# A change to a kernel

A Trainium2 kernel in Tile. Each change is traced through the code before it is run; then its result is given, and at the end why.

## The inputs

From the reference program:

~~~python
D_MODEL = 1024
BATCH = 1
SEQ = 1024
DEPTH = 2
DEC_BATCH = 8
DEC_SEQ = 1
PAST_LEN = 8192
PAGE_SIZE = 128
H_RET = 4
RET_DK = 128
RET_DV = 128
RET_W = H_RET * RET_DV
RET_CHUNK = 128
GM_GROUPS = 4
GM_CH = 128
GM_W = GM_GROUPS * GM_CH
GMLP_CHUNK = 128
MIX_W = RET_W + GM_W
IN_W = 4 * RET_W + 2 * GM_W
D_FF = 2048
CONV_W = 3
ROPE_BASE = 10000.0
EPS = 1e-6
kernel_name = "hybrid_retention_gmlp_convffn_step"
_drawn_inputs = setup_inputs
def setup_inputs(seed: int = 0) -> dict:
    key = jax.random.key(seed)
    ks = jax.random.split(key, 24)
    def nrm(k, shape, s):
        return jax.random.normal(k, shape, jnp.float32) * s
    D = D_MODEL
    return {
        "x_prompt": nrm(ks[0], (BATCH, SEQ, D), 1.0),
        "x_sample": nrm(ks[1], (DEC_BATCH, DEC_SEQ, D), 1.0),
        "state_ret": nrm(ks[2], (DEPTH, DEC_BATCH, H_RET, RET_DK, RET_DV), 0.5),
        "state_conv": nrm(ks[3], (DEPTH, DEC_BATCH, CONV_W - 1, 2 * D_FF), 1.0),
        "c_prompt": nrm(ks[4], (BATCH, D), 1.0),
        "c_sample": nrm(ks[5], (DEC_BATCH, D), 1.0),
        "w_ada": nrm(ks[6], (DEPTH, D, 6 * D), D ** -0.5),
        "b_ada": nrm(ks[7], (DEPTH, 6 * D), 0.01),
        "g_mix": 1.0 + nrm(ks[8], (DEPTH, D), 0.01),
        "w_in": nrm(ks[9], (DEPTH, D, IN_W), D ** -0.5),
        "ret_gn_gain": 1.0 + nrm(ks[10], (DEPTH, RET_W), 0.01),
        "gmlp_ln_gain": 1.0 + nrm(ks[11], (DEPTH, GM_W), 0.01),
        "w_s": nrm(ks[12], (DEPTH, GM_GROUPS, GMLP_CHUNK, GMLP_CHUNK), GMLP_CHUNK ** -0.5),
        "b_s": 1.0 + nrm(ks[13], (DEPTH, GM_GROUPS, GMLP_CHUNK), 0.1),
        "w_out": nrm(ks[14], (DEPTH, MIX_W, D), MIX_W ** -0.5),
        "g_ffn": 1.0 + nrm(ks[15], (DEPTH, D), 0.01),
        "w_up": nrm(ks[16], (DEPTH, D, 2 * D_FF), D ** -0.5),
        "conv_w": nrm(ks[17], (DEPTH, CONV_W, 2 * D_FF), CONV_W ** -0.5),
        "conv_b": nrm(ks[18], (DEPTH, 2 * D_FF), 0.01),
        "w_down": nrm(ks[19], (DEPTH, D_FF, D), D_FF ** -0.5),
        "g_final": 1.0 + nrm(ks[20], (D,), 0.01),
    }
def setup_inputs(seed=0):
    import zlib
    import numpy as np
    out = dict(_drawn_inputs(seed))
    spreads = {}
    factors = {'g_mix': 5.33,
     'ret_gn_gain': 8.0,
     'gmlp_ln_gain': 5.633,
     'g_ffn': 5.493,
     'conv_b': 7.856,
     'g_final': 5.91}
    for name, (base, spread) in spreads.items():
        noise = np.random.default_rng([zlib.crc32(name.encode()), seed]).standard_normal(out[name].shape)
        drawn = base * np.exp(spread * noise) if base else spread * noise
        out[name] = __import__('jax').numpy.asarray(drawn.astype(out[name].dtype))
    for name, factor in factors.items():
        out[name] = (out[name] * factor).astype(out[name].dtype)
    return out
~~~

## The kernel

This version passes the check below. Parts that the changes do not touch are left out, as marked.

~~~python
from contextlib import ExitStack
import concourse.bass as bass
import concourse.tile as tile
from concourse import mybir
from concourse._compat import with_exitstack
F32 = mybir.dt.float32
F32R = mybir.dt.float32r
I32 = mybir.dt.int32
ACTF = mybir.ActivationFunctionType
ALU = mybir.AluOpType
AX = mybir.AxisListType
DEPTH = 2
D = 1024
SEQ = 1024
NB = 8
T = SEQ + NB
CW = 344
NC3 = 3
KT = 8
DFF = 2048
EPS = 1e-6
PAST = 8192
SLOT = T + 2
NSLOT = 23
QW = CW // 4
RS = 64.0 / 9.0
GAMMA = [1.0 - 2.0 ** (-5.0 - h) for h in range(4)]
P_GMIX, P_GFFN, P_GN, P_LN, P_CW, P_CB, P_ADA, P_W00, P_B0, NPAR = 0, 8, 16, 20, 24, 120, 152, 200, 204, 208
OUT_GROUPS = ((0, 1, 4), (5, 2), (3, 6, 7))
DOWN_GROUPS = ((0, 1), (2, 3), (4, 5), (6, 7), (8, 9, 10), (11, 12), (13, 14, 15))
DOWN_AFTER = {2: 0, 4: 1, 6: 2, 8: 3, 11: 4, 15: 5}
GROUPS3 = ((0, 1, 2), (3, 4, 5), (6, 7))
ORDER = (2, 0, 1)
RAW = 2
BUDGET = 2
ADA = (1, 0, 2, 3, 4, 5)
KB = 1.31
class Task:
    def __init__(self, gen, after, prio):
        self.gen, self.after, self.prio = gen, after, prio
        self.ready, self.done = 0, False
class Side:
    def __init__(self):
        self.q, self.now = [], 0
    def add(self, gen, after=(), prio=1):
        t = Task(gen, tuple(after), prio)
        i = 0
        while i < len(self.q) and self.q[i].prio <= prio:
            i += 1
        self.q.insert(i, t)
        return t
    def tick(self, us):
        self.now += us
        n = BUDGET
        for t in list(self.q):
            if t.ready <= self.now and all(a.done for a in t.after):
                try:
                    t.ready = self.now + (next(t.gen) or 1.0)
                except StopIteration:
                    t.done = True
                    self.q.remove(t)
                n -= 1
                if not n:
                    break
    def drain(self, *tasks):
        while not all(t.done for t in tasks):
            self.tick(0.5)
@with_exitstack
# ... lines 69 to 73 left out
):
    nc = tc.nc
    cp = ctx.enter_context(tc.tile_pool(name="const", bufs=1))
    lp = ctx.enter_context(tc.tile_pool(name="layer", bufs=1))
    tp = ctx.enter_context(tc.tile_pool(name="slots", bufs=NSLOT))
    sp = ctx.enter_context(tc.tile_pool(name="small", bufs=2))
    pb = ctx.enter_context(tc.tile_pool(name="pbank", bufs=8, space=bass.MemoryType.PSUM))
    dp = ctx.enter_context(tc.tile_pool(name="dram", bufs=2, space=bass.MemoryType.DRAM))
    side = Side()
    count = [0]
    def slot(name, dt=F32):
        count[0] += 1
        return tp.tile([128, SLOT], dt, tag="t", name=f"{name}_{count[0]}")
    def bank(name):
        count[0] += 1
        return pb.tile([128, 512], F32, tag="bank", name=f"{name}_{count[0]}")
    def big():
        return bank("big")
    def sps():
        return bank("side")
    def small(shape, name, bufs=2):
        count[0] += 1
        return sp.tile(shape, F32, tag=name, name=f"{name}_{count[0]}", bufs=bufs)
    def v3(t, off=0):
        return t[:, off:off + T].rearrange("p (c n) -> p c n", c=NC3)
    ident = cp.tile([128, 128], F32, name="ident")
    ones_m = cp.tile([128, 32], F32, name="ones_m")
    qms = [cp.tile([128, 8, 32], F32, name=f"qm{i}") for i in range(1)]
    tri = cp.tile([128, 128], F32, name="tri")
    dec = cp.tile([128, 16], F32, name="dec")
    pars = cp.tile([128, DEPTH, NPAR], F32, name="pars")
    gf = cp.tile([128, 8], F32, name="gf")
    X = cp.tile([128, KT, T], F32, name="X")
    XS = cp.tile([128, KT, NB], F32, name="XS")
    ACS = cp.tile([128, KT, NB], F32, name="ACS")
    Hh = cp.tile([128, KT, T + 2], F32R, name="Hh")
    Hl = cp.tile([128, KT, T + 2], F32R, name="Hl")
    Hhf = Hh.bitcast(F32)
    vrows = cp.tile([128, DEPTH, 4, NB], F32, name="vrows")
    craw = slot("craw")[:, 0:256].rearrange("p (k b) -> p k b", k=KT)
    scond = cp.tile([128, KT, 32], F32, name="scond")
    pieces, units = [], []
    for l in range(DEPTH):
        def add(*aps):
            pieces.extend(aps)
            units.append(len(aps))
        def head(h):
            return [w_in[l, m] for m in (8 + h, 4 + h, h, 12 + h)]
        def group(g):
            return [w_in[l, 20 + g], w_in[l, 16 + g]]
        def rows(w, groups):
            o = 0
            for g in groups:
                yield [w[l, o + i] for i in range(len(g))]
                o += len(g)
        out, down = list(rows(w_out, OUT_GROUPS)), list(rows(w_down, DOWN_GROUPS))
        h0 = head(0)
        add(*h0[0:2])
# ... lines 132 to 138 left out
        for p in range(16):
            if p == 0:
                add(w_up[l, 0], w_up[l, 16])
            else:
                add(w_up[l, p])
                add(w_up[l, 16 + p])
# ... lines 145 to 147 left out
    def split(t, n):
        hi, lo = slot("hi", F32R), slot("lo", F32R)
        nc.scalar.activation(out=hi[:, 0:n], in_=t[:, 0:n], func=ACTF.Copy)
        nc.vector.tensor_tensor(out=lo[:, 0:n], in0=t[:, 0:n], in1=hi.bitcast(F32)[:, 0:n], op=ALU.subtract)
        return hi, lo
    class Weights:
        def __init__(self):
            self.raw, self.split = {}, {}
            self.issued = self.started = self.done = self.n = self.unit = 0
        def issue(self, upto):
            while self.issued < min(upto, len(pieces)):
                t = slot("raw")
                nc.sync.dma_start(out=t[:, 0:1024], in_=pieces[self.issued])
                self.raw[self.issued] = t
                self.issued += 1
        def high(self):
            i = self.started
            self.issue(i + 1)
            hi = slot("hi", F32R)
            nc.scalar.activation(out=hi[:, 0:1024], in_=self.raw[i][:, 0:1024], func=ACTF.Copy)
            self.split[i] = [hi]
            self.started += 1
            self.issue(self.started + RAW)
        def low(self):
            i = self.done
            lo = slot("lo", F32R)
            nc.vector.tensor_tensor(
                out=lo[:, 0:1024], in0=self.raw.pop(i)[:, 0:1024], in1=self.split[i][0].bitcast(F32)[:, 0:1024],
                op=ALU.subtract)
            self.split[i].append(lo)
            self.done += 1
        def prepare(self):
            if self.started == self.done:
                self.high()
            self.low()
        def ahead(self):
            if self.done < self.started:
                self.low()
            if self.unit < len(units) and self.started < min(self.n + units[self.unit], len(pieces)):
                self.high()
        def get(self, lazy=0):
            k = units[self.unit]
            while self.done < self.n + k - lazy:
                self.prepare()
            r = range(self.n, self.n + k)
            self.n += k
            self.unit += 1
            return r
        def __getitem__(self, i):
            while self.done <= i:
                self.prepare()
            return self.split[i]
        def tile(self, unit, t):
            hi, lo = self[unit[t // 8]]
            c = (t % 8) * 128
            return hi[:, c:c + 128], lo[:, c:c + 128]
    W = Weights()
    def mm3(out, whi, wlo, rhi, rlo, start, stop):
        nc.tensor.matmul(out, whi, rhi, start=start, stop=False)
        nc.tensor.matmul(out, whi, rlo, start=False, stop=False)
        nc.tensor.matmul(out, wlo, rhi, start=False, stop=stop)
    def chunk(c, last=0):
        n = CW + (last if c == NC3 - 1 else 0)
        return n, slice(c * CW, c * CW + n)
    def cols(c):
        return slice(c * CW, (c + 1) * CW)
    def unit(evac, R):
        u = W.get()
        a, b = None, small([128, 1], "wb", 4)
        for c in range(NC3):
            n, s = chunk(c, 2)
            ps = big()
            for k in range(KT):
                hi, lo = W.tile(u, k)
                mm3(ps[:, 0:n], hi, lo, Hh[:, k, s], Hl[:, k, s], k == 0, k == KT - 1)
                i = c * KT + k + 1
                if i in (3, 8, 21):
                    W.ahead()
                if i % 3 == 0 and i < NC3 * KT:
                    side.tick(KB)
            if c == 0:
                a = slot("row")
# ... lines 230 to 232 left out
        evac((a, b))
        side.tick(KB)
    def joint(evacs, norms, order, ready, R):
        u = W.get()
        ab = [(slot("row"), small([128, 1], "wb", 4)) for _ in evacs]
        for o, c in enumerate(order):
            n, s = chunk(c, 2)
            for i, (a, b) in enumerate(ab):
                ready(c, i)
                ps = big()
                for k in range(KT):
                    hi, lo = W.tile(u, i * 8 + k)
                    mm3(ps[:, 0:n], hi, lo, Hh[:, k, s], Hl[:, k, s], k == 0, k == KT - 1)
                    side.tick(KB / 3)
                nc.scalar.activation(out=a[:, cols(c)], in_=ps[:, 0:CW], func=ACTF.Copy)
                if c == NC3 - 1:
                    nc.scalar.activation(out=b, in_=ps[:, CW:CW + 1], func=ACTF.Copy)
                if (o, i) in ((1, 1), (2, 0)):
                    W.ahead()
        side.drain(*norms)
        for e, (a, b) in zip(evacs, ab):
            nc.vector.tensor_tensor(out=a[:, 0:T], in0=a[:, 0:T], in1=R[:, 0:T], op=ALU.mult)
            e((a, b))
    def partial(acts, gt, first):
        u = W.get(lazy=1)
        K = len(acts)
        for m in range(KT):
            i = 0
            for c in range(NC3):
                ps = big()
                for k, (ah, al) in enumerate(acts):
                    hi, lo = W.tile(u, m * K + k)
                    mm3(ps[:, 0:CW], hi, lo, ah[:, cols(c)], al[:, cols(c)], k == 0, k == K - 1)
                    i += 1
                    if i % 3 == 0 and i < NC3 * K:
                        side.tick(KB)
                x = X[:, m, cols(c)]
                nc.vector.scalar_tensor_tensor(
                    out=x, in0=ps[:, 0:CW], scalar=gt[:, m, 0:1], in1=x, op0=ALU.mult, op1=ALU.add)
            if first:
                nc.vector.tensor_copy(ACS[:, m], ps[:, CW - NB:CW])
            else:
                nc.vector.tensor_tensor(out=ACS[:, m], in0=ps[:, CW - NB:CW], in1=ACS[:, m], op=ALU.add)
            if m < 2 and W.done < u[-1] + 1:
                W.prepare()
            elif m >= 3:
                W.ahead()
            side.tick(KB)
    def rsqrt(x, y, t):
        tt, stt = nc.vector.tensor_tensor, nc.vector.scalar_tensor_tensor
        nc.vector.tensor_scalar(
            out=y.bitcast(I32), in0=x.bitcast(I32), scalar1=-0.5, scalar2=float(0x5F1FFFF9),
            op0=ALU.mult, op1=ALU.add)
        tt(out=t, in0=y, in1=y, op=ALU.mult)
        stt(out=t, in0=t, scalar=-0.703952253, in1=x, op0=ALU.mult, op1=ALU.mult)
        stt(out=y, in0=t, scalar=0.703952253 * 2.38924456, in1=y, op0=ALU.add, op1=ALU.mult)
        tt(out=t, in0=y, in1=y, op=ALU.mult)
        tt(out=t, in0=t, in1=x, op=ALU.mult)
        stt(out=t, in0=t, scalar=-10.0 / 3.0, in1=t, op0=ALU.add, op1=ALU.mult)
        stt(out=y, in0=t, scalar=5.0, in1=y, op0=ALU.add, op1=ALU.mult)
    def squares(c, ms, hold, add=True):
        n = CW if c < 2 else CW - NB
        t = v3(slot("sq"))
        o, x = t[:, 0:len(ms), 0:n], X[:, ms[0]:ms[-1] + 1, c * CW:c * CW + n]
        nc.scalar.activation(out=o, in_=x, func=ACTF.Square)
        hold.append(t)
        if add and len(hold) == 2:
            a, b = hold
            nc.vector.tensor_tensor(out=a[:, :, 0:n], in0=a[:, :, 0:n], in1=b[:, :, 0:n], op=ALU.add)
    def add_squares(c, hold, gate=None):
        n = CW if c < 2 else CW - NB
        a, _, d = hold
        tt = nc.vector.tensor_tensor
        tt(out=a[:, 0:2, 0:n], in0=a[:, 0:2, 0:n], in1=d[:, 0:2, 0:n], op=ALU.add)
        if c == 2:
            if gate is not None:
                g = small([128, KT, NB], "gs")
                tt(out=g, in0=ACS, in1=gate[:, :, 1:9], op=ALU.mult)
                tt(out=XS, in0=XS, in1=g, op=ALU.add)
            q = small([128, KT, NB], "gs")
            nc.scalar.activation(out=q, in_=XS, func=ACTF.Square)
            for j, ms in enumerate(((0, 1, 2), (3, 4, 5), (6, 7))):
# ... lines 315 to 317 left out
    def inv_rms(rows):
        ps = sps()
        for i, a in enumerate(rows):
            for j in range(4):
                nc.tensor.matmul(
                    ps[32 * j:32 * j + 32, 0:QW], ones_m, a[:, j * QW:(j + 1) * QW], start=(i == 0),
                    stop=(i == len(rows) - 1), tile_position=(0, 32 * j))
        w = small([128, 3, QW], "rw", 1)
        nc.vector.tensor_scalar(
            out=w[:, 0], in0=ps[:, 0:QW], scalar1=EPS * RS, scalar2=None, op0=ALU.add)
        rsqrt(w[:, 0], w[:, 1], w[:, 2])
        return w[:, 1]
    def spread(w, js=range(4)):
        r = sps()
        for j in js:
            nc.tensor.matmul(
                r[:, j * QW:(j + 1) * QW], ident[:, 32 * j:32 * j + 1].to_broadcast([128, 128]), w,
                start=True, stop=True)
        return r
    def to_dram(w):
        rd = dp.tile([4, QW], F32, tag="rd", name=f"rd{count[0]}")
        nc.gpsimd.dma_start(out=rd, in_=w[0:128:32])
        return rd
    def from_dram(o, rd):
        nc.sync.dma_start(out=o, in_=rd.rearrange("j n -> (j n)")[0:o.shape[1]].partition_broadcast(128))
    def columns(B):
        b, t = B[:, :, 0:1].to_broadcast([128, KT, 2]), slice(T, T + 2)
        nc.scalar.activation(out=Hh[:, :, t], in_=b, func=ACTF.Copy)
        nc.vector.tensor_tensor(out=Hl[:, :, t], in0=b, in1=Hhf[:, :, t], op=ALU.subtract)
    def scaled(c, ms, A, late):
        n = CW if c < 2 else CW - NB
        s = slice(c * CW, c * CW + n)
        for m in ms:
            a, x = A[:, m, 0:1], X[:, m, s]
            nc.scalar.activation(out=Hh[:, m, s], in_=x, func=ACTF.Copy, scale=a)
            late.append(lambda x=x, a=a, m=m: nc.vector.scalar_tensor_tensor(
                out=Hl[:, m, s], in0=x, scalar=a, in1=Hhf[:, m, s], op0=ALU.mult, op1=ALU.subtract))
    def norm(c, hold, R, A, B, gate=None, dma=True, wait=0):
        n = CW if c < 2 else CW - NB
        if wait:
            yield wait
        rows = add_squares(c, hold, gate)
        yield 5 if wait else 4
        w = inv_rms(rows)
        yield 4
        if dma:
            rd = to_dram(w)
        if c == 2 or not dma:
            r = spread(w, (3,) if dma else range(4))
        yield 1
        o = R[:, c * CW:c * CW + n]
        if dma:
            from_dram(o, rd)
        else:
            nc.scalar.activation(out=o, in_=r[:, 0:n], func=ACTF.Copy)
        if c == 2:
            q = small([128, KT, NB], "gs")
            ss = slice(SEQ, T)
            rb = r[:, CW - NB:CW].unsqueeze(1).to_broadcast([128, KT, NB])
            nc.vector.tensor_tensor(out=q, in0=XS, in1=rb, op=ALU.mult)
            nc.vector.tensor_tensor(out=q, in0=q, in1=A[:, :, 1:9], op=ALU.mult)
            nc.vector.tensor_tensor(out=q, in0=q, in1=B[:, :, 1:9], op=ALU.add)
            nc.scalar.activation(out=Hh[:, :, ss], in_=q, func=ACTF.Copy)
            nc.vector.tensor_tensor(out=Hl[:, :, ss], in0=q, in1=Hhf[:, :, ss], op=ALU.subtract)
    def norm_out(c, hold, xg, g, out, gate=None):
        n = CW if c < 2 else CW - NB
        s = slice(c * CW, c * CW + n)
        last = c == ORDER[-1]
        if last:
            rows = [t[:, j] for t, ms in zip(hold, GROUPS3) for j in range(len(ms))]
        else:
            rows = add_squares(c, hold, gate)
            yield 4
        w = inv_rms(rows)
        yield 3.5
        r = spread(w)
        rs = slot("rs")[:, 0:CW]
        nc.scalar.activation(out=rs, in_=r[:, 0:CW], func=ACTF.Copy)
        for ms in GROUPS3:
            if ms[0] == 0:
                t = xg
                for j, m in enumerate(ms):
                    nc.gpsimd.tensor_tensor(out=t[:, j, 0:n], in0=t[:, j, 0:n], in1=rs[:, 0:n], op=ALU.mult)
            else:
                t = v3(slot("nt"))
                for j, m in enumerate(ms):
                    nc.vector.scalar_tensor_tensor(
                        out=t[:, j, 0:n], in0=X[:, m, s], scalar=g[:, m:m + 1], in1=r[:, 0:n],
                        op0=ALU.mult, op1=ALU.mult)
            q = nc.scalar if last and ms[0] == 0 else nc.sync
            q.dma_start(out=out[:, ms[0]:ms[-1] + 1, s], in_=t[:, 0:len(ms), 0:n])
            if ms[0] == 0 and c == 2:
                q = small([128, KT, NB], "gs")
                rb = r[:, CW - NB:CW].unsqueeze(1).to_broadcast([128, KT, NB])
                nc.vector.tensor_tensor(out=q, in0=XS, in1=rb, op=ALU.mult)
                nc.gpsimd.tensor_tensor(
                    out=q, in0=q, in1=g.unsqueeze(2).to_broadcast([128, KT, NB]), op=ALU.mult)
                nc.sync.dma_start(out=out[:, :, SEQ:T], in_=q)
            if not last:
                yield 1
    def rows_scale():
        R = slot("R")
        nc.gpsimd.memset(R[:, SEQ:T], 1.0)
        return R
    def final_partial(acts, gt, A, B=None, out=None):
        u = W.get(lazy=1)
        K = len(acts)
        norms = []
        R = None
        if out is None:
            R = rows_scale()
            columns(B)
        for o, c in enumerate(ORDER):
            n = CW if c < 2 else CW - NB
            s = slice(c * CW, (c + 1) * CW)
            hold, late = [], []
            for ms in GROUPS3:
                pss = {}
                mk = [(m, k) for m in ms for k in range(K)]
                if o == 0 and ms[0] == 0:
                    mk.sort(key=lambda q: q[1])
                for i, (m, k) in enumerate(mk):
                    hi, lo = W.tile(u, m * K + k)
                    if k == 0:
                        pss[m] = big()
                    ps = pss[m]
                    mm3(ps[:, 0:CW], hi, lo, acts[k][0][:, s], acts[k][1][:, s], k == 0, k == K - 1)
                    if k == K - 1:
                        xs = X[:, m, c * CW:c * CW + n]
                        nc.vector.scalar_tensor_tensor(
                            out=xs, in0=ps[:, 0:n], scalar=gt[:, m, 0:1], in1=xs, op0=ALU.mult, op1=ALU.add)
                        if c == 2:
                            nc.vector.tensor_tensor(out=ACS[:, m], in0=ps[:, n:CW], in1=ACS[:, m], op=ALU.add)
                    if i % K == K - 1 and i < len(mk) - 1:
                        side.tick(K * KB / 3)
                while late:
                    late.pop(0)()
                if out is None:
                    scaled(c, ms, A, late)
                squares(c, ms, hold, out is None or o < 2)
                if o == 0 and ms[0] == 0:
                    W[u[-1]]
                if o >= 1 and out is None:
                    W.ahead()
                side.tick(K * KB / 3)
            while late:
                late.pop(0)()
            gate = gt if c == 2 else None
            if out is not None:
                xg = v3(slot("xg"))
                for j, m in enumerate(GROUPS3[0]):
                    nc.scalar.activation(
                        out=xg[:, j, 0:n], in_=X[:, m, c * CW:c * CW + n], func=ACTF.Copy, scale=A[:, m:m + 1])
            norms.append(side.add(
                norm(c, hold, R, A, B, gate, wait=(0, 9, 5)[o]) if out is None else norm_out(c, hold, xg, A, out, gate),
                after=norms[-1:] if out is None and o < 2 else (), prio=0))
        return R, norms
    class Ada:
        def __init__(self, l, mod):
            self.l, self.mod, self.raw, self.i = l, mod, {}, 0
        def issue(self, upto):
            while self.i < min(upto, 48):
                t = slot("ada")
                nc.sync.dma_start(out=t[:, 0:1024], in_=w_ada[self.l, ADA[self.i // 8], self.i % 8])
                self.raw[self.i] = t
                self.i += 1
        def part(self, p, ahead, by=2):
            mod = self.mod
            first = ADA.index(p) * 8
            self.issue(first + by)
            yield 2
            ps = sps()
            for k0 in range(0, KT, by):
                self.issue(first + min(k0 + by + ahead, KT))
                for k in range(k0, k0 + by):
                    w = self.raw.pop(first + k)
                    for j in range(4):
                        nc.tensor.matmul(
                            ps[32 * j:32 * j + 32, 0:256], scond[:, k, :], w[:, j * 256:(j + 1) * 256],
                            start=(k == 0), stop=(k == KT - 1), tile_position=(0, 32 * j))
                yield 3
            t = small([128, 256], "adat", 1)
            nc.scalar.activation(out=t, in_=ps[:, 0:256], func=ACTF.Copy)
            yield 4.5
            ps = sps()
            for n in range(2):
                nc.tensor.transpose(ps[:, n * 128:(n + 1) * 128], t[:, n * 128:(n + 1) * 128], ident)
            src = ps[:, 0:256].rearrange("p (n j b) -> p j n b", n=2, j=4)[:, :, :, 0:9]
            bias = pars[:, self.l, P_ADA + p * 8:P_ADA + (p + 1) * 8].rearrange("p (j n) -> p j n", n=2)
            nc.vector.tensor_tensor(
                out=mod[p].rearrange("p (j n) b -> p j n b", n=2), in0=src,
                in1=bias.unsqueeze(3).to_broadcast([128, 4, 2, 9]), op=ALU.add)
            if p in (0, 3):
                sh = mod[p]
                nc.vector.tensor_tensor(
                    out=sh[:, :, 1:9], in0=sh[:, :, 1:9], in1=sh[:, :, 0:1].to_broadcast([128, 8, 8]),
                    op=ALU.subtract)
            if p in (1, 4):
                g0 = P_GMIX if p == 1 else P_GFFN
                gb = pars[:, self.l, g0:g0 + 8].unsqueeze(2).to_broadcast([128, 8, 9])
                nc.vector.scalar_tensor_tensor(
                    out=mod[p], in0=mod[p], scalar=1.0, in1=gb, op0=ALU.add, op1=ALU.mult)
    mod = cp.tile([128, 7, 8, 9], F32, name="mod")
    mods = [[mod[:, p if p < 5 else 5 + l] for p in range(6)] for l in range(DEPTH)]
    adas = [Ada(l, mods[l]) for l in range(DEPTH)]
    def col(l, c):
        return pars[:, l, c:c + 1]
    def halves(src, evac):
        pss = [sps(), sps()]
        for q in range(8):
            nc.tensor.transpose(
                pss[q // 4][:, q % 4 * 128:(q % 4 + 1) * 128], src[:, q * 128:(q + 1) * 128], ident)
        for hf, ps in enumerate(pss):
            evac(hf, ps)
    def row_norm(rows, extra, y, qd=None):
        st, mv = small([128, 9, 6], "st"), small([128, 9, 2], "mv")
        f, x, t = [small([128, 9], nm) for nm in ("fac", "facx", "fact")]
        parts = [rows[:, q * 128:(q + 1) * 128] for q in range(8)] + [extra]
        for q, r in enumerate(parts):
            nc.vector.bn_stats(out=st[:, q], in_=r)
        yield y[0]
        for q in range(9):
            nc.vector.bn_aggr(out=mv[:, q], in_=st[:, q])
        k = 0 if qd is None else 8
        nc.vector.tensor_scalar(
            out=x[:, k:9], in0=mv[:, k:9, 1], scalar1=RS, scalar2=EPS * RS, op0=ALU.mult, op1=ALU.add)
        if qd is not None:
            nc.vector.tensor_scalar(
                out=x[:, 0:8], in0=mv[:, 0:8, 1], scalar1=qd[0], scalar2=EPS * RS, op0=ALU.mult, op1=ALU.add)
        rsqrt(x, f, t)
        if qd is not None:
            nc.vector.tensor_scalar(out=f[:, 0:8], in0=f[:, 0:8], scalar1=qd[1], scalar2=None, op0=ALU.mult)
        yield y[1]
        for q, r in enumerate(parts):
            nc.vector.tensor_scalar(
                out=r, in0=r, scalar1=mv[:, q, 0:1], scalar2=f[:, q:q + 1], op0=ALU.subtract, op1=ALU.mult)
    class Head:
        def __init__(self, l, h, R, cos, sin):
            self.l, self.h, self.R, self.cos, self.sin = l, h, R, cos, sin
            self.tasks = []
        def rope_evac(self, ps, name):
            q, b = ps
            sw = slot(name + "s")
            nc.scalar.activation(out=q[:, 0:T], in_=q[:, 0:T], func=ACTF.Identity, bias=b)
            nc.scalar.activation(out=sw[0:64, 0:T], in_=q[64:128, 0:T], func=ACTF.Copy)
            nc.scalar.activation(out=sw[64:128, 0:T], in_=q[0:64, 0:T], func=ACTF.Copy)
            self.sw = sw
            return q
        def rope(self, q, sw):
            nc.vector.tensor_tensor(out=q[:, 0:T], in0=q[:, 0:T], in1=self.cos[:, 0:T], op=ALU.mult)
            nc.vector.tensor_tensor(out=sw[:, 0:T], in0=sw[:, 0:T], in1=self.sin[:, 0:T], op=ALU.mult)
            nc.vector.tensor_tensor(out=q[:, 0:T], in0=q[:, 0:T], in1=sw[:, 0:T], op=ALU.add)
        def evac_v(self, ps):
            self.v, b = ps
            nc.scalar.activation(out=self.v[:, 0:T], in_=self.v[:, 0:T], func=ACTF.Identity, bias=b)
            self.tasks.append(side.add(self.task_v()))
        def evac_k(self, ps):
            self.k = self.rope_evac(ps, "k")
            self.tasks.append(side.add(self.task_k(self.sw), after=self.tasks))
        def evac_q(self, ps):
            self.q = self.rope_evac(ps, "q")
            self.tasks.append(side.add(self.task_q(self.sw), after=self.tasks))
        def evac_g(self, ps):
            self.g, b = ps
            nc.scalar.activation(out=self.g[:, 0:T], in_=self.g[:, 0:T], func=ACTF.Silu, bias=b)
            self.tasks.append(side.add(self.task_o(), after=self.tasks))
        def evacs(self):
            return [self.evac_v, self.evac_k, self.evac_q, self.evac_g]
        def task_v(self):
            self.vt = slot("vt")
            yield 3
            def ev(hf, ps):
                nc.scalar.activation(out=self.vt[:, hf * 512:(hf + 1) * 512], in_=ps, func=ACTF.Copy)
            ps = sps()
            nc.tensor.transpose(ps[0:8, 0:128], self.v[:, SEQ:T], ident)
            halves(self.v, ev)
            vs = small([8, 128], "tok")
            nc.scalar.activation(out=vs, in_=ps[0:8, 0:128], func=ACTF.Copy, scale=128.0 ** -0.5)
            yield 1
            vd = dp.tile([8, 128], F32, tag="vd", name=f"vd{self.l}{self.h}")
            nc.gpsimd.dma_start(out=vd, in_=vs)
            self.S0 = slot("S0")
            nc.gpsimd.dma_start(
                out=self.S0[:, 0:1024].rearrange("p (b e) -> p b e", b=8), in_=s_ret[self.l, self.h])
            yield 5.5
            self.vb = slot("vb")
            nc.sync.dma_start(
                out=self.vb[:, 0:1024], in_=vd.rearrange("b e -> (b e)").partition_broadcast(128))
        def task_k(self, sw):
            h = self.h
            yield 3
            self.rope(self.k, sw)
            kt = slot("kt")
            yield 5
            def ev(hf, ps):
                nc.scalar.activation(
                    out=kt[:, hf * 512:(hf + 1) * 512], in_=ps, func=ACTF.Identity, scale=dec[:, h:h + 1])
            halves(self.k, ev)
            yield 4
            vb = self.vb[:, 0:1024]
            vb8 = vb.rearrange("p (b e) -> p b e", b=8)
# ... lines 619 to 621 left out
            S = self.S[:, 0:1024].rearrange("p (c e) -> p c e", c=8)
# ... lines 623 to 627 left out
            for hf, ps in enumerate(pss):
                for q in range(4):
                    c = hf * 4 + q
                    kv = ps[:, q * 128:(q + 1) * 128]
                    if c == 0:
                        nc.vector.tensor_copy(S[:, 0], kv)
                    else:
                        nc.vector.scalar_tensor_tensor(
                            out=S[:, c], in0=S[:, c - 1], scalar=GAMMA[h] ** 128, in1=kv, op0=ALU.mult, op1=ALU.add)
# ... lines 637 to 689 left out
            def ev(hf, ps):
                s = slice(hf * 512, (hf + 1) * 512)
                nc.vector.scalar_tensor_tensor(
                    out=mix[:, s], in0=ps, scalar=gain, in1=self.g[:, s], op0=ALU.mult, op1=ALU.mult)
# ... lines 694 to 701 left out
    class Group:
        def __init__(self, l, g, R, wst, bsb):
            self.l, self.g, self.R, self.wst, self.bsb = l, g, R, wst, bsb
            self.tasks = []
        def evac_vv(self, ps):
            self.vv, b = ps
            nc.scalar.activation(out=self.vv[:, 0:T], in_=self.vv[:, 0:T], func=ACTF.Gelu_apprx_tanh, bias=b)
            self.tasks.append(side.add(self.task_v()))
        def evac_u(self, ps):
            self.u, b = ps
            nc.scalar.activation(out=self.u[:, 0:T], in_=self.u[:, 0:T], func=ACTF.Gelu_apprx_tanh, bias=b)
            self.tasks.append(side.add(self.task_s(), after=self.tasks))
        def evacs(self):
            return [self.evac_vv, self.evac_u]
# ... lines 716 to 719 left out
            def ev(hf, ps):
                nc.scalar.activation(out=self.vn[:, hf * 512:(hf + 1) * 512], in_=ps, func=ACTF.Copy)
# ... lines 722 to 756 left out
    class Ffn:
        def __init__(self, l, R, cbs, acol):
            self.l, self.R, self.cbs, self.acol = l, R, cbs, acol
            self.f, self.tasks = {}, {}
        def get(self, *ps):
            side.drain(*[self.tasks[p] for p in ps])
            return [tuple(t[:, 0:T] for t in self.f.pop(p)) for p in ps]
        def conv(self, ps, i):
            l = self.l
            w = [col(l, P_CW + 32 * t + i) for t in range(3)]
            c = slot("c")
            nc.gpsimd.memset(c[:, T:SLOT], 0.0)
            a, b = ps
            nc.scalar.activation(out=a[:, 0:T], in_=a[:, 0:T], func=ACTF.Identity, bias=b)
            nc.scalar.activation(
                out=c[:, 0:T], in_=a[:, 0:T], func=ACTF.Identity, scale=w[2], bias=col(l, P_CB + i))
            nc.scalar.activation(out=self.acol[:, i], in_=a[:, SEQ - 2:T], func=ACTF.Copy)
            return a, c
        def taps(self, ac, i):
            a, c = ac
            w = [col(self.l, P_CW + 32 * t + i) for t in range(3)]
            for off, wt in ((1, w[1]), (2, w[0])):
                nc.vector.scalar_tensor_tensor(
                    out=c[:, off:off + T], in0=a[:, 0:T], scalar=wt, in1=c[:, off:off + T],
                    op0=ALU.mult, op1=ALU.add)
                yield 1.5
            nc.vector.scalar_tensor_tensor(
                out=c[:, SEQ:T], in0=a[:, SEQ:T], scalar=w[2], in1=self.cbs[:, i], op0=ALU.mult, op1=ALU.add)
            return c
        def evac_a(self, ps, p):
            ac = self.conv(ps, p)
            def rest():
                yield 3
                self.c1 = yield from self.taps(ac, p)
                nc.scalar.activation(out=self.c1[:, 0:T], in_=self.c1[:, 0:T], func=ACTF.Silu)
            self.first = side.add(rest())
        def evac_b(self, ps, p):
            ac = self.conv(ps, 16 + p)
            def rest():
                yield 5
                c1, c2 = self.c1, (yield from self.taps(ac, 16 + p))
                yield 4
                nc.vector.tensor_tensor(out=c2[:, 0:T], in0=c2[:, 0:T], in1=c1[:, 0:T], op=ALU.mult)
                hi, lo = slot("ahi", F32R), slot("alo", F32R)
                nc.scalar.activation(out=hi[:, 0:T], in_=c2[:, 0:T], func=ACTF.Copy)
                yield 2.5
                nc.vector.tensor_tensor(
                    out=lo[:, 0:T], in0=c2[:, 0:T], in1=hi.bitcast(F32)[:, 0:T], op=ALU.subtract)
                self.f[p] = (hi, lo)
            self.tasks[p] = side.add(rest(), after=[self.first])
        def evacs(self, p):
            return [lambda ps: self.evac_a(ps, p), lambda ps: self.evac_b(ps, p)]
    with tc.manual_schedule():
# ... lines 810 to 819 left out
        nc.scalar.activation(out=scond, in_=craw, func=ACTF.Silu)
        def load_x(c, ms=slice(0, KT)):
            s = slice(c * CW, (c + 1) * CW)
            nc.sync.dma_start(out=X[:, ms, s], in_=xT[:, ms, s])
        A, B = mods[0][1], mods[0][0]
        for ms in GROUPS3:
            load_x(0, slice(ms[0], ms[-1] + 1))
        W.issue(2)
        adas[0].issue(8)
        load_x(1)
        load_x(2)
        R = rows_scale()
        holds = [[], [], []]
        ns = [norm(c, holds[c], R, A, B, dma=False) for c in range(NC3)]
        def operands(c):
            for ms in GROUPS3:
                late = []
                scaled(c, ms, A, late)
                for f in late:
                    f()
        def chunk_squares(c):
            for ms in GROUPS3:
                squares(c, ms, holds[c])
        def steps(g, n=1):
            for _ in range(n):
                next(g, None)
        wm = slot("wm", F32R)
        nc.vector.tensor_copy(wm[:, 0:512], ones_m[:, 0:1].to_broadcast([128, 512]))
        wps = sps()
        def warm(n):
            for _ in range(n):
                nc.tensor.matmul(wps, wm[:, 0:128], wm[:, 0:512], start=True, stop=True)
        warm(4)
        chunk_squares(0)
        W.prepare()
        W.prepare()
        steps(ns[0])
        scale = adas[0].part(1, 8, 1)
        for n in (4, 2, 2, 2, 2, 2, 2, 2, 3, 0):
            next(scale, None)
            warm(n)
        steps(scale)
        warm(6)
        W.issue(3)
        adas[0].issue(16)
        shift = adas[0].part(0, 8)
        u = list(W.get())
        ab = [(slot("row"), small([128, 1], "wb", 4)) for _ in range(2)]
        operands(0)
        operands(1)
        chunk_squares(2)
        steps(ns[2])
        W.prepare()
        u += list(W.get())
        def first(c, i, between=None):
            n, s = chunk(c, 2)
            ps = big()
            a, b = ab[i]
            for k in range(KT):
                if between is not None:
                    between(k)
                hi, lo = W.tile(u, i * 8 + k)
                mm3(ps[:, 0:n], hi, lo, Hh[:, k, s], Hl[:, k, s], k == 0, k == KT - 1)
            nc.scalar.activation(out=a[:, cols(c)], in_=ps[:, 0:CW], func=ACTF.Copy)
            if c == NC3 - 1:
                nc.scalar.activation(out=b, in_=ps[:, CW:CW + 1], func=ACTF.Copy)
        first(0, 0)
        first(0, 1)
        operands(2)
        first(1, 0)
        first(1, 1)
        steps(ns[2])
        ab.append((slot("row"), small([128, 1], "wb", 4)))
        first(0, 2)
        steps(shift, 5)
        steps(ns[2])
        steps(ns[0])
        def meanwhile(k):
            if k == 3:
                steps(shift, 2)
                steps(ns[2])
                columns(B)
                chunk_squares(1)
                steps(ns[1])
        first(1, 2, meanwhile)
        steps(ns[0])
        W.high()
        first(2, 0)
        steps(ns[0])
        steps(ns[1])
        W.low()
        first(2, 1)
        steps(ns[1], 2)
        def scaled_rows(i):
            a, _ = ab[i]
            nc.vector.tensor_tensor(out=a[:, 0:T], in0=a[:, 0:T], in1=R[:, 0:T], op=ALU.mult)
            return ab[i]
        for l in range(DEPTH):
            mod = mods[l]
            gt1, gt2 = mod[2], mod[5]
            cos, sin = slot("cos"), slot("sin")
            nc.sync.dma_start(out=cos[:, 0:T], in_=rope[0])
            nc.sync.dma_start(out=sin[:, 0:T], in_=rope[1])
            wst = lp.tile([128, 4, 128], F32, tag="la", name=f"wst{l}")
            bsb = lp.tile([128, 4, 128], F32, tag="lb", name=f"bsb{l}")
            nc.sync.dma_start(out=wst, in_=wsT[l])
            nc.sync.dma_start(out=bsb, in_=bs[l].partition_broadcast(128))
            heads = [Head(l, h, R, cos, sin) for h in range(4)]
            grps = [Group(l, g, R, wst, bsb) for g in range(4)]
            def run_units(ev):
                for e in ev:
                    unit(e, R)
            def mixes(ks):
                objs = [(heads + grps)[k] for k in ks]
                side.drain(*[o.tasks[-1] for o in objs])
                return [tuple(t[:, 0:T] for t in o.mix) for o in objs]
            ev = heads[0].evacs()
            if l == 0:
                ev[0](scaled_rows(0))
                ev[1](scaled_rows(1))
                first(2, 2, lambda k: side.tick(KB / 3))
                ev[2](scaled_rows(2))
                del ev[:3]
            else:
                joint(ev[:2], norms, ORDER, lambda c, i: side.drain(norms[0]), R)
                del ev[:2]
            nc.gpsimd.affine_select(
                out=wst, in_=wst, pattern=[[0, 4], [1, 128]], channel_multiplier=-1, base=0,
                compare_op=ALU.is_ge, fill=0.0)
            ada_t = {}
            if l == 0:
                for p in range(2, 6):
                    ada_t[p] = side.add(adas[0].part(p, 2), after=list(ada_t.values())[-1:], prio=2)
            run_units(ev)
            run_units(heads[1].evacs())
            run_units(grps[0].evacs())
            run_units(grps[1].evacs())
            if l == 0:
                side.drain(ada_t[2])
            partial(mixes(OUT_GROUPS[0]), gt1, True)
            for h in (2, 3):
                run_units(heads[h].evacs())
            for g in (2, 3):
                run_units(grps[g].evacs())
            partial(mixes(OUT_GROUPS[1]), gt1, False)
            a = mixes(OUT_GROUPS[2])
            if l == 0:
                side.drain(*ada_t.values())
            sc = slot("sconv")
            scv = sc[:, 0:512].rearrange("p (r i b) -> p r i b", r=2, b=8)
            nc.gpsimd.dma_start(out=scv, in_=s_conv[l])
            nc.gpsimd.dma_start(out=ncs0_o[l], in_=s_conv[l, :, 1])
            cbs = lp.tile([128, 32, 8], F32, tag="la", name=f"cbs{l}")
            acol = lp.tile([128, 32, 10], F32, tag="lb", name=f"acol{l}")
            def bc(c0):
                return pars[:, l, c0:c0 + 32].unsqueeze(2).to_broadcast([128, 32, 8])
            nc.gpsimd.tensor_tensor(out=cbs, in0=scv[:, 0], in1=bc(P_CW), op=ALU.mult)
            nc.gpsimd.tensor_tensor(out=scv[:, 1], in0=scv[:, 1], in1=bc(P_CW + 32), op=ALU.mult)
            nc.gpsimd.tensor_tensor(out=cbs, in0=cbs, in1=scv[:, 1], op=ALU.add)
            nc.gpsimd.tensor_tensor(out=cbs, in0=cbs, in1=bc(P_CB), op=ALU.add)
            R, norms = final_partial(a, gt1, mod[4], mod[3])
            ffn = Ffn(l, R, cbs, acol)
            nxt = None
            for p in range(16):
                if p == 0:
                    joint(ffn.evacs(0), norms, ORDER, lambda c, i: side.drain(norms[0]), R)
                    if l + 1 < DEPTH:
                        for q in ADA:
                            nxt = side.add(adas[l + 1].part(q, 2), after=[nxt] if nxt else [], prio=2)
                else:
                    run_units(ffn.evacs(p))
                if p in DOWN_AFTER:
                    partial(ffn.get(*DOWN_GROUPS[DOWN_AFTER[p]]), gt2, p == 2)
            if nxt:
                side.drain(nxt)
            nc.gpsimd.dma_start(out=acol_o[l], in_=acol)
            fs = ffn.get(*DOWN_GROUPS[-1])
            if l + 1 < DEPTH:
                R, norms = final_partial(fs, gt2, mods[l + 1][1], mods[l + 1][0])
            else:
                _, norms = final_partial(fs, gt2, gf, out=yT)
        nc.gpsimd.dma_start(out=vr_o, in_=vrows)
        side.drain(*norms)
def kernel(**inputs):
    import numpy as np
    import concourse.bacc as _bacc
    import concourse.tile as _tile
    from concourse import mybir as _mybir
    from concourse.bass_utils import run_bass_kernel_spmd as _run
    a = {k: np.asarray(v) for k, v in inputs.items()}
    f32 = np.float32
    L = DEPTH
    def feat(x):
        return np.moveaxis(x.reshape(x.shape[:-1] + (-1, 128)), -1, -2)
    x_all = np.concatenate([a["x_prompt"][0], a["x_sample"][:, 0]], 0)
    xT = x_all.T.reshape(8, 128, T).transpose(1, 0, 2)
    c_all = np.concatenate([a["c_prompt"], a["c_sample"], np.zeros((23, D), f32)], 0)
    cT = c_all.T.reshape(8, 128, 32).transpose(1, 0, 2)
    def cols(w):
        m = w.shape[2] // 128
        return w.reshape(L, 8, 128, m, 128).transpose(0, 3, 2, 1, 4).reshape(L, m, 128, 1024)
    def rows(w, groups):
        t = w.reshape(L, -1, 128, 8, 128)
        o = np.concatenate([t[:, list(g)].transpose(0, 3, 1, 2, 4).reshape(L, -1, 128, 128) for g in groups], 1)
        return o.reshape(L, -1, 8, 128, 128).transpose(0, 1, 3, 2, 4).reshape(L, -1, 128, 1024)
    w_ada = a["w_ada"].reshape(L, 8, 128, 6, 1024).transpose(0, 3, 1, 2, 4)
    s_ret = a["state_ret"].transpose(0, 2, 3, 1, 4)
    s_conv = a["state_conv"].reshape(L, NB, 2, 32, 128).transpose(0, 4, 2, 3, 1)
    wsT = a["w_s"].transpose(0, 3, 1, 2)
    par = np.concatenate([
        feat(a["g_mix"]), feat(a["g_ffn"]), feat(a["ret_gn_gain"]), feat(a["gmlp_ln_gain"]),
        feat(a["conv_w"]).transpose(0, 2, 1, 3).reshape(L, 128, 96), feat(a["conv_b"]), feat(a["b_ada"]),
        np.repeat(a["w_s"][:, None, :, 0, 0], 128, 1), np.repeat(a["b_s"][:, None, :, 0], 128, 1),
    ], 2)
    arg = (f32(-np.log(10000.0)) * np.arange(64, dtype=f32) / f32(64)).astype(f32)
    freq = np.exp(arg.astype(np.float64)).astype(f32)
    pos = np.concatenate([np.arange(SEQ), np.full(NB, PAST)]).astype(f32)
    ang = (pos[None, :] * freq[:, None]).astype(f32)
    cos, sin = np.cos(ang.astype(np.float64)).astype(f32), np.sin(ang.astype(np.float64)).astype(f32)
    rope = np.stack([np.concatenate([cos, cos], 0), np.concatenate([-sin, sin], 0)])
    i = np.arange(128, dtype=np.float64)
    g = np.array(GAMMA, np.float64)
    s = 128.0 ** -0.5
    cmask = i[:, None] <= i[None, :]
    qd = g[None, :] ** (i[:, None] + 1.0)
    cdec = np.concatenate([
        s * g[None, :] ** (127.0 - i[:, None]), qd, RS * qd * qd, s * g[None, :] ** -(i[:, None] + 1.0)], 1)
    ident = np.eye(128)
    ins = {
        "xT": xT, "cT": cT, "w_in": cols(a["w_in"]), "w_out": rows(a["w_out"], OUT_GROUPS), "w_up": cols(a["w_up"]),
        "w_down": rows(a["w_down"], DOWN_GROUPS), "w_ada": w_ada, "s_ret": s_ret, "s_conv": s_conv, "wsT": wsT,
        "bs": a["b_s"], "par": par, "gfin": feat(a["g_final"]),
        "rope": rope.astype(f32), "cmask": cmask.astype(f32), "cdec": cdec.astype(f32), "ident": ident.astype(f32),
    }
    outs = {
        "yT": (128, 8, T), "acol": (L, 128, 32, 10), "ncs0": (L, 128, 32, NB), "rp": (L, 4, 128, 128),
        "rs": (L, 4, 128, NB, 128), "vr": (128, L, 4, NB),
    }
    nc = _bacc.Bacc("TRN2", target_bir_lowering=False, num_devices=1)
    arrays, args = {}, []
    for name, v in ins.items():
        v = np.ascontiguousarray(v)
        arrays[f"in_{name}"] = v
        args.append(nc.dram_tensor(f"in_{name}", v.shape, _mybir.dt.from_np(v.dtype), kind="ExternalInput").ap())
    for name, shape in outs.items():
        args.append(nc.dram_tensor(f"out_{name}", shape, F32, kind="ExternalOutput").ap())
    with _tile.TileContext(nc) as tc:
        tile_hybrid_decoder_step(tc, *args)
    r = _run(nc, [arrays], core_ids=[0])
    o = {n: np.asarray(r.results[0][f"out_{n}"]) for n in outs}
    y = o["yT"].transpose(2, 1, 0).reshape(T, D)
    ac = o["acol"].transpose(0, 3, 2, 1).reshape(L, 10, 4096)
    b1 = o["ncs0"].transpose(0, 3, 2, 1).reshape(L, NB, 4096)
    return (
        np.ascontiguousarray(y[None, :SEQ]),
        np.ascontiguousarray(y[SEQ:, None]),
        np.ascontiguousarray(o["rp"][:, None]),
        np.ascontiguousarray(ac[:, None, 0:2]),
        np.ascontiguousarray(o["rs"].transpose(0, 3, 1, 2, 4)),
        np.ascontiguousarray(np.stack([b1, ac[:, 2:10]], 2)),
        np.ascontiguousarray(o["vr"].transpose(1, 3, 2, 0).reshape(L, NB, 1, 512)),
    )
~~~

## The check

Each version is built for the chip and then run in the instruction-level simulator with its race detector on. The run must end, and the outputs must be finite and agree with the reference within bounds. A version can fail by a data race, a semaphore race, a deadlock, NaN or inf, wrong values, a read of memory that it has not written, or a refusal by the build. The simulator fills memory that was never written with NaN and refuses most reads of bytes that still belong to an earlier tile. Tile gives a tile its slot at its first write; tiles of one tag take their slots in the order in which the code first writes them, while other ready work may be reordered; a deadlock over slots is found when the kernel is built. The race detector takes semaphore waits and drains, with what follows from them, as order. Queue order serves between TensorE's matmuls and transposes, except in the row-tile case below; on another engine it does not order a compute instruction's write after an earlier compute instruction's read, whatever the distance. It also counts as data races, when nothing orders them, two engines on one PSUM bank and 32-partition quadrant, reads included; two matmuls from different row tiles of one tiling mode into one bank and quadrant; and two Pool instructions in which different Q7 cores both read or both write the same 16 partitions, the cores being counted from each operand's start partition. A wait on an engine's compute instruction covers its earlier compute instructions. Most reads of SBUF or PSUM bytes last written under another tensor's name are refused, padding included.

## Change 1, to the kernel above

~~~diff
--- before.py
+++ after.py
@@ -485,17 +485,20 @@
             mod = self.mod
             first = ADA.index(p) * 8
             self.issue(first + by)
-            yield 2
+            yield 2 if ahead else 9
             ps = sps()
             for k0 in range(0, KT, by):
-                self.issue(first + min(k0 + by + ahead, KT))
+                if ahead:
+                    self.issue(first + min(k0 + by + ahead, KT))
                 for k in range(k0, k0 + by):
                     w = self.raw.pop(first + k)
                     for j in range(4):
                         nc.tensor.matmul(
                             ps[32 * j:32 * j + 32, 0:256], scond[:, k, :], w[:, j * 256:(j + 1) * 256],
                             start=(k == 0), stop=(k == KT - 1), tile_position=(0, 32 * j))
-                yield 3
+                if not ahead:
+                    self.issue(first + min(k0 + 2 * by, KT))
+                yield 3 if ahead or k0 + by == KT else 9
             t = small([128, 256], "adat", 1)
             nc.scalar.activation(out=t, in_=ps[:, 0:256], func=ACTF.Copy)
             yield 4.5
@@ -985,7 +988,7 @@
                     joint(ffn.evacs(0), norms, ORDER, lambda c, i: side.drain(norms[0]), R)
                     if l + 1 < DEPTH:
                         for q in ADA:
-                            nxt = side.add(adas[l + 1].part(q, 2), after=[nxt] if nxt else [], prio=2)
+                            nxt = side.add(adas[l + 1].part(q, 0, 4), after=[nxt] if nxt else [], prio=2)
                 else:
                     run_units(ffn.evacs(p))
                 if p in DOWN_AFTER:
~~~

### Trace

1. Hunks.
 - `yield 2 if ahead else 9`: the pause after the first loads becomes 9 when `ahead` is 0.
 - `if ahead:` now guards the load-ahead `issue` inside the k0 loop.
 - A new `issue(first + min(k0 + 2 * by, KT))` follows the matmuls when `ahead` is 0. It touches tag "t" tiles named "ada".
 - The last pause is 9, or 3 on the final trip.
 - The call for layer 1 becomes `part(q, 0, 4)`, so by=4. Other calls use ahead 2 or 8 and keep their old path. Shapes, PSUM use and `mod` writes are unaltered.

2. Is each popped piece loaded? For q=1, `first` = 0. `self.issue(first + by)` loads 0..3. Trip k0=0 pops 0,1,2,3, then issues up to min(8,8)=8, loading 4..7. Trip k0=4 pops 4..7 and issues up to min(12,8)=8, which loads nothing. For the second part first=8: loads 8..11, pops them, loads 12..15, pops them. The last part has first=40 and ends at 48, the bound in `min(upto, 48)`. Every pop finds its key, and each DMA writes columns 0:1024, exactly what the matmuls read. `after=[nxt]` keeps the parts in sequence.

3. Accumulation flags: k runs 0..7 in two groups, `start=(k == 0)` and `stop=(k == KT - 1)` once each per column tile. The four j outputs occupy four quadrants of one bank, and k=0 comes first in each. Sums are the same as with by=2.

4. PSUM life: `ps` is first written at k0=0 and read by the activation after pauses 9+3=12; with by=2 it was 4 pauses of 3, also 12. Alongside it live one or two `big()` banks in `unit` or `partial`. The conv tasks take no bank. The pool's 8 banks hold this.

5. Slots: does holding four "ada" tiles across ticks exhaust 23? With ahead=2, by=2 the hold between ticks was 2 and the peak 4 inside one step. Now it is 4 between ticks. At k0=0 the four reads precede the four new first writes in code order, so the count remains 4 rather than 8. That is at most 2 more beside other work.

6. Hand count at the end of p=2's second `unit`, call `W.ahead()` at i=21. The next unit has two pieces. Current weight hi/lo 2, piece one hi/lo 2, piece two hi plus new lo 2, its raw plus two prefetched 3: 9. Rows `a` 2, R 1, f[0] and f[1] 4, `c1` 1, ada 4. Total 21. After `conv`, c adds one while the third raw and the first unit's row are gone: 20.

7. Count in `partial` after p=2, m>=3: acts 4, two down pieces 4, next piece hi+lo 2 with 3 raws at the moment of `low`, R 1, p=2's c2/hi/lo 3, ada 4: total 21. After p=1, p=3 or p=5 the counts are lower. The unseen lines of `unit` could add a tile, though the seen part shows only `a = slot("row")`. This fits in 23.

8. Do the longer parts reach the three-member group after p=11, or p=15, where f holds more? One part waits 9+9+3+4.5; rounded to 1.31 ticks that is about 27.5. Six take about 165, plus some loss to BUDGET. A `unit` has 8 ticks, about 10.5, so a p takes 21; a two-member `partial` has 16 ticks, also 21. From p=1: two p's and a partial make 63, again 126 after p=4's partial, and 168 after p=6. The parts finish near p=6 or p=7, and slippage to p=8 still meets a two-member group. The 6-slot act groups come later, without ada tiles.

9. Early end: right after `joint`, p=0 leaves two a/c pairs, 4 slots. Weights with an ahead piece in `low` take 7, row 1, R 1, ada 4: 17. `sc`, cos and sin have had their last readers.

10. `mod` sharing: `mods` puts p<5 of both layers in one place. Do later writes hurt? Layer 0 readers of mod[0..4] precede in code: `joint` ends with `side.drain(*norms)` before `side.add`. Layer 0's gate gt2 is mod[:,5], while layer 1 writes mod[:,6]. Delayed writes only come later. `side.drain(nxt)` precedes `final_partial` with mods[1], and the last part's completion implies the others.

11. Queue cycles: the ada loads go on sync, in code order with the weight loads. A load waiting for a slot waits on readers earlier in code, since step 7 stays below 23; PE readers then wait on earlier DMAs. Tile supplies the semaphores, so no new race arises.

12. Weighing: nothing found. The riskiest new access is the block of four ada loads issued after the k0=0 matmuls; `self.raw.pop(first + k)` ahead of it puts their predecessors' last reads first, and slots peak near 21 of 23. Remaining doubt is the unseen lines of `unit`. The forecast is a pass.

Verdict before the run: it passes the check (chance of passing: 93 in 100).

### Result

The version passed the check. It also gave the right result on a Trainium2 chip.

## Why change 1 passed

A near version deadlocked:

~~~text
DeadlockException: Deadlock detected!
Tile lo_144_1165 (needed by I-1166, InstTensorTensor from kernel.py::174) is waiting for a slot of tag 't' of pool 'slots' (bufs=23); all of that tag's slots are held by R_12_125, S0_131_1071, S0_89_751, S_120_998, ada_134_1107, ada_135_1109, ada_136_1111, ada_137_1113, cos_75_669, hi_118_993, hi_141_1144, ks_138_1126, lo_124_1034, raw_107_874, raw_119_995, raw_142_1146, row_125_1036, row_52_435, row_95_778, sin_76_670, vb_143_1148, vt_115_981, vt_79_685.
If the tiles on a line above must be live at the same time, raise bufs= for their tag or give some of them another tag.
  line 1069, in kernel: with _tile.TileContext(nc) as tc:
~~~

From that version to this one:

~~~diff
--- before.py
+++ after.py
@@ -953,5 +953,5 @@
             if l == 0:
                 for p in range(2, 6):
-                    ada_t[p] = side.add(adas[0].part(p, 0, 4), after=list(ada_t.values())[-1:], prio=2)
+                    ada_t[p] = side.add(adas[0].part(p, 2), after=list(ada_t.values())[-1:], prio=2)
             run_units(ev)
             run_units(heads[1].evacs())
~~~

The risk is slot pressure in tag "t" (`NSLOT = 23`): `part(q, 0, 4)` keeps four "ada" tiles across ticks where `part(p, 2)` keeps two. The change confines this to layer 1's parts, queued after `joint` in layer 0's FFN. There the heads have been drained, so `cos`, `sin`, `vt`, `S0` and `vb` have had their last readers. A hand count gives 21 at p=2's second unit and at most 21 in the partial after p=2. Inside a part, `self.raw.pop(first + k)` and the matmuls precede the new `issue`, so four loads follow four last reads and the count stays four.

The near version differs only in the `ada_t` line, which gave layer 0's parts the same arguments while the heads run. Its message lists 23 holders: ada_134 to ada_137 beside R, S, cos, sin, two S0, two vt, vb, ks, three rows and weights. The waiter is `lo_144_1165`, a subtraction, likely the one in `low()`. The message does not name the closing wait. Here `adas[0].part(p, 2)` holds two at that place, likely leaving enough room; that count is not run. The slot limit comes from the message and the code.

The trace in hindsight. The forecast was right. Steps 5 to 8 decided it. Recounted: step 6 is 9 for weights plus 2, 1, 4, 1 and 4, so 21; step 7 is 4+4+2+3+1+3+4, so 21; step 8's pauses sum to 25.5, about 27.5 in ticks, and six make about 165, ending before the three-member group after p=11; step 9 is 4+7+1+1+4, so 17.

Steps 6 and 7 rested on the left-out lines of `unit`; the pass settles that these did not bring a deadlock. Step 9 noted that `cos` and `sin` were finished, which is part of the difference the near version shows; the trace did not weigh layer 0's unchanged `part(p, 2)` as protection.

To carry over. When a background task is made to hold more tiles of a shared tag across ticks, count the slots at every place where that task is queued. Four tiles fit beside the FFN of this kernel, and the same four deadlocked the build beside the retention heads.
